# A change to a kernel

A Trainium2 kernel in raw Bass. Each change is traced through the code before it is run; then its result is given, and at the end why.

## The inputs

From the reference program:

~~~python
D_MODEL = 1024
BATCH = 1
SEQ = 256
DEPTH = 2
N_MEM = 256
ATT_GROUPS = ((128, 1), (512, 4), (2048, 16))
N_ATT_GROUPS = len(ATT_GROUPS)
ATT_HEADS = 4
ATT_HEAD_DIM = 128
ATT_WIDTH = ATT_HEADS * ATT_HEAD_DIM
Q_BLOCK = 128
HGRN_EXPAND = 128
HGRN_WIDTH = D_MODEL
HGRN_HEADS = HGRN_WIDTH // HGRN_EXPAND
HGRN_CHUNK = 64
D_FF = 2816
X_HEADS = 4
X_HEAD_DIM = D_MODEL // X_HEADS
ROPE_THETA = 10000.0
EPS = 1e-6
IN_SIZES = (N_ATT_GROUPS * ATT_WIDTH,) * 3 + (HGRN_WIDTH,) * 4 + (D_MODEL,) * 2
N_IN = sum(IN_SIZES)
HEAD_DIM = 64
D_MIX = D_MODEL
N_HEADS_A = 4
N_HEADS_B = 4
N_HEADS_C = D_MIX // HEAD_DIM - N_HEADS_A - N_HEADS_B
ROPE_DIM = HEAD_DIM // 4
ROPE_THETA_2 = 500000.0
MOBA_BLOCK = 256
MOBA_TOPK = 3
DSA_TOPK = 256
IDX_HEADS = 8
IDX_DIM = 64
N_MOD = 9
RMS_EPS = 1e-6
NEG = -1e30
D_IN = sum(SPLIT_SIZES)
_drawn_inputs = setup_inputs
def setup_inputs(seed=0):
    out = dict(first_inputs(seed))
    for name, value in second_inputs(seed + 1).items():
        if name != "x":
            out[name + "_2"] = value
    return out
def setup_inputs(seed=0):
    import zlib
    import numpy as np
    out = dict(_drawn_inputs(seed))
    spreads = {}
    factors = {'ffn1_norm': 3.086,
     'hgrn_head_norm': 4.608,
     'xattn_norm': 8.0,
     'mem_norm': 7.478,
     'ffn2_norm': 3.87,
     'qk_g_2': 8.0,
     'out_g_2': 4.01}
    for name, (base, spread) in spreads.items():
        noise = np.random.default_rng([zlib.crc32(name.encode()), seed]).standard_normal(out[name].shape)
        drawn = base * np.exp(spread * noise) if base else spread * noise
        out[name] = __import__('jax').numpy.asarray(drawn.astype(out[name].dtype))
    for name, factor in factors.items():
        out[name] = (out[name] * factor).astype(out[name].dtype)
    return out
~~~

## The kernel

This version passes the check below. Parts that the changes do not touch are left out, as marked.

~~~python
from contextlib import ExitStack
import numpy as np
import concourse.bass as bass
from concourse import mybir
F32 = mybir.dt.float32
F32R = mybir.dt.float32r
BF16 = mybir.dt.bfloat16
I32 = mybir.dt.int32
U8 = mybir.dt.uint8
ACT = mybir.ActivationFunctionType
ALU = mybir.AluOpType
AX = mybir.AxisListType
P = 128
T = 256
D = 1024
KD = D // P
DEPTH = 2
D_FF = 2816
CHUNKS = D_FF // T
EPS = 1e-6
GROUPS = ((128, 1), (512, 4), (2048, 16))
NG = len(GROUPS)
HEADS = 4
DH = 128
# ... lines 25 to 30 left out
TILE = 2048
FFN_TILES = 3 * CHUNKS
TWO_PI = 2 * np.pi
FFN_A = 0
MIX = FFN_A + FFN_TILES
# ... lines 36 to 42 left out
X_Q = M_KV1 + 6
X_O = X_Q + 4
FFN_B = X_O + 4
TILES_1 = FFN_B + FFN_TILES
HD = 64
HA, HB, HC = 4, 4, 8
# ... lines 49 to 68 stand in the diff
USES_2 = [(TILES_2 - j + RING - 1) // RING for j in range(RING)]
V1_FFN1, V1_MIX, V1_HEAD, V1_X, V1_MEM, V1_FFN2 = (KD * i for i in range(6))
V1_W = 6 * KD
V2_NORM, V2_OUT, V2_QK, V2_ADA = 0, 3 * KD, 4 * KD, 4 * KD + 4
V2_W = V2_ADA + 72
VEC_1 = 0
VEC_2 = VEC_1 + DEPTH * V1_W
VEC_LB = VEC_2 + DEPTH * V2_W
VEC_FIN = VEC_LB + DEPTH * KD
VEC_C = VEC_FIN + KD
VEC_INV = VEC_C + KD
VEC_W = VEC_INV + 1
# ... lines 81 to 90 left out
RUN = 64
class Chain:
    def __init__(self, eng, sem):
        self.eng, self.sem, self.n = eng, sem, 0
    def __call__(self, ins):
# ... lines 96 to 102 stand in the diff
        def sem(name):
            return ctx.enter_context(nc.semaphore(name))
        ring = sb("ring", [P, RING, TILE])
        x = sb("x", [P, KD, T])
        h = sb("h", [P, KD, T])
        mem = sb("mem", [P, KD, T])
        ffn_x_at = nc.sbuf_base
        qk = sb("qk", [P, 24, T])
        val = sb("val", [P, 2, NG * HEADS * DH])
        ffn_w_at = nc.sbuf_base
        hq = sb("hq", [P, KD, T])
        hk = sb("hk", [P, KD, T])
        hb = sb("hb", [P, KD, T])
        hi = sb("hi", [P, 2, D])
        a_hg = sb("a_hg", [P, HG, 3, P])
        att = sb("att", [P, HEADS, T])
        assert nc.sbuf_base - ffn_w_at == SPLITS * 2 * TILE * 4
        w_hi = nc.alloc_sbuf_tensor_at("w_hi", [P, SPLITS, TILE], F32R, offset=ffn_w_at)
        w_lo = nc.alloc_sbuf_tensor_at("w_lo", [P, SPLITS, TILE], F32R, offset=ffn_w_at + SPLITS * TILE * 4)
# ... lines 122 to 125 left out
        e_buf = [sb("e0", [P, KD, T]), sb("e1", [P, KD, T])]
        prob = [sb("prob0", [P, 9 * P]), sb("prob1", [P, 9 * P])]
        prob_t = sb("prob_t", [P, NG, 3 * P])
        con_sb = sb("con_sb", [P, C_W])
        vec_sb = sb("vec_sb", [P, VEC_W])
        lm = sb("lm", [P, LEVELS, P], U8)
        cos1 = sb("cos1", [P, T])
        sin1 = sb("sin1", [P, T])
        rope_a = sb("rope_a", [P, 2, T])
        rope_b = sb("rope_b", [P, 2, T])
# ... lines 136 to 142 stand in the diff
        small2 = sb("small2", [P, 2 * IDX])
        one = sb("one", [P, 1])
        eps = sb("eps", [P, 1])
        silu_c = sb("silu_c", [P, KD])
# ... lines 147 to 152 stand in the diff
        ident, ones = C(C_ID, P), C(C_ONE, P)
        loaded = [sem(f"slot_loaded{j}") for j in range(RING)]
        first = sem("tile_done")
        s = {"tile_done": first}
        for name in (
            "dve_chain", "act_chain", "pool_chain", "w_hi_ready", "w_lo_ready", "silu_done", "hidden_step", "prod_done", "x_ready", "sq_ready",
            "ss_ready", "var_ready", "rstd_ready", "h_ready", "evac_done", "forget_exp", "forget_ready", "log_ready",
            "cumsum_ready", "decay_arg", "decay_exp", "e_ready", "level_done", "level_used", "a_zeroed", "rot_done",
# ... lines 161 to 167 stand in the diff
            s[name] = sem(name)
        nums = [v.num for v in s.values()]
        layer_sems = range(min(nums), max(nums) + 1)
        S = type("S", (), s)
        def slot_wait(pe, l, block, p, m=0):
            j = p % RING
            if block == 1:
                before = l * (16 * USES_1[j]) + 16 * (p // RING + 1)
            else:
                before = l * (16 * USES_2[j]) + 16 * (DEPTH * USES_1[j] + p // RING + 1)
            pe.wait_ge(loaded[j], before + m * 16 if not isinstance(m, int) else before)
        def block_w(p, k, n):
            return ring[:, p % RING, k * T + n * P:k * T + (n + 1) * P]
        def project(pe, l, block, p, bank, src, m=0, start=True):
            slot_wait(pe, l, block, p, m)
            for n in range(2):
                for k in range(KD):
                    mm = nc.tensor.matmul(ps[:, bank, n * T:(n + 1) * T], block_w(p, k, n), src[:, k, :],
                                          start=(k == 0), stop=(k == KD - 1))
            mm.then_inc(S.tile_done, 1)
        def project_tok(pe, l, block, p, bank, src):
            slot_wait(pe, l, block, p)
# ... lines 190 to 194 left out
            mm.then_inc(S.tile_done, 1)
        def stream_in(sp, l, tiles, base, last_layer):
            full = tiles // RING
            with sp.Fori(1, full) as g:
                for j in range(RING):
                    sp.wait_ge(S.tile_done, g * RING + (j - RING + 1))
                    sp.dma_start(ring[:, j, :], tile_at(g * RING + l * tiles + (base + j))).then_inc(loaded[j], 16)
            for p in range(full * RING, tiles):
                sp.wait_ge(S.tile_done, p - RING + 1)
                sp.dma_start(ring[:, p % RING, :], tile_at(l * tiles + (base + p))).then_inc(loaded[p % RING], 16)
            def ahead(l):
                for j in range(RING):
                    last = (tiles - 1 - j) // RING * RING + j
                    sp.wait_ge(S.tile_done, last + 1)
                    sp.dma_start(ring[:, j, :], tile_at(l * tiles + (base + tiles + j))).then_inc(loaded[j], 16)
# ... lines 210 to 217 left out
        def norm_act(act, chain, n, x_count, sq, src=x, between=None):
            for half in range(2):
                if x_count:
                    act.wait_ge(S.x_ready, x_count)
# ... lines 222 to 228 left out
        def norm_pe(pe, n, sq):
# ... lines 230 to 233 left out
            mm.then_inc(S.ss_ready, 1)
# ... lines 235 to 238 left out
        def rstd_dve(dve, chain, n):
            dve.wait_ge(S.ss_ready, n + 1)
            nc.vector.tensor_scalar(var[:], ps[:, 0, 0:T], 1.0 / D, EPS, ALU.mult, ALU.add).then_inc(S.var_ready, 1)
            dve.wait_ge(S.rstd_ready, n + 1)
            refine(chain, rstd[:], var[:])
        def norm_dve(dve, chain, n, x_count, gain, shift=None, src=x, dst=h, split=False, stats=True, between=None):
            if x_count:
                dve.wait_ge(S.x_ready, x_count)
            for k in range(KD):
                ins = nc.vector.tensor_scalar(dst[:, k, :], src[:, k, :], gain[:, k:k + 1], None, ALU.mult)
            chain(ins)
            if between:
                between()
            if stats:
                rstd_dve(dve, chain, n)
            for half in range(2):
                part = dst[:, 4 * half:4 * half + 4, :]
                ins = nc.vector.tensor_tensor(part, part, rstd[:].unsqueeze(1).broadcast_to([P, 4, T]), ALU.mult)
                if shift is not None:
                    chain(ins)
                    for k in range(4 * half, 4 * half + 4):
                        ins = nc.vector.tensor_scalar(dst[:, k, :], dst[:, k, :], shift[:, k:k + 1], None, ALU.add)
                if split:
                    chain(ins)
                    hi_, lo = (b[:, 4 * half:4 * half + 4, :] for b in (h_hi, h_lo))
                    chain(nc.vector.tensor_copy(hi_, part))
                    ins = nc.vector.tensor_tensor(lo, part, hi_.bitcast(F32), ALU.subtract)
                ins.then_inc(S.h_ready, 1)
        def triple(out, hi_w, lo_w, hi_x, lo_x, start, stop, group=False):
# ... lines 268 to 271 left out
        def ffn_pe(pe, p0, f, n):
            def split_wait(t, m):
                pe.wait_ge(S.w_lo_ready, count(f, t, m))
            def gate_up(i, t, bank, m, inputs=None):
                for which, done in ((0, S.silu_done), (1, S.prod_done)):
                    pe.wait_ge(done, i + (CHUNKS * f + 1))
# ... lines 278 to 286 left out
                    mm.then_inc(S.tile_done, 1)
            def down(i, t, buf, m):
                pe.wait_ge(S.prod_done, i + (CHUNKS * f + 3))
                split_wait(t, m)
                for k in range(2):
                    for d in range(KD):
                        w = slice(k * D + d * P, k * D + (d + 1) * P)
# ... lines 294 to 296 left out
                mm.then_inc(S.tile_done, 1)
            for b in range(4):
                nc.tensor.matmul(ps[:, 4 + b, :], zeros[:, 0:P], zeros[:], start=True, stop=True)
            pe.wait_ge(S.h_ready, 2 * n + 1)
            gate_up(0, 0, 0, 0, inputs=2 * n + 2)
            with pe.Fori(0, CHUNKS // 2) as m:
                for b in range(2):
                    t = 2 + 3 * b
# ... lines 305 to 310 stand in the diff
        def done(p0, t, m):
            return p0 + t + 1 if isinstance(m, int) else m * RING + (p0 + t + 1)
        def first_high(act, l, block, p0, tiles=range(SPLITS)):
            for t in tiles:
                slot_wait(act, l, block, p0 + t)
                nc.scalar.activation(w_hi[:, t, :], ring[:, (p0 + t) % RING, :], ACT.Copy).then_inc(S.w_hi_ready, 1)
        def ffn_act(act, l, block, p0, f):
            def split(t, m):
                if isinstance(m, int) and t >= FFN_TILES:
                    return
                act.wait_ge(S.tile_done, done(p0, t - SPLITS, m))
                slot_wait(act, l, block, p0 + t, m)
                nc.scalar.activation(w_hi[:, t % SPLITS, :], ring[:, (p0 + t) % RING, :],
                                     ACT.Copy).then_inc(S.w_hi_ready, 1)
            def silu(t, b, m):
                act.wait_ge(S.tile_done, done(p0, t, m))
                nc.scalar.activation(g_buf[b], ps[:, b, :], ACT.Silu).then_inc(S.silu_done, 1)
# ... lines 328 to 351 left out
        def ffn_dve(dve, p0, f, split_before):
            def split(t, m):
                low_split(dve, p0, f, t, m)
            def gated(i, t, b, m):
                dve.wait_ge(S.silu_done, i + (CHUNKS * f + 3))
                dve.wait_ge(S.tile_done, done(p0, t, m))
# ... lines 358 to 383 left out
        def residual(dve, p_last, bank, scale):
            for b in range(4):
                dve.wait_ge(S.tile_done, p_last(b) + 1)
                if isinstance(scale, float):
                    part = x[:, 2 * b:2 * b + 2, :].rearrange("p k t -> p (k t)")
                    nc.vector.scalar_tensor_tensor(out=part, in0=ps[:, bank + b, :], scalar=scale, in1=part,
                                                   op0=ALU.mult, op1=ALU.add).then_inc(S.x_ready, 1)
                else:
# ... lines 392 to 395 left out
                    ins.then_inc(S.x_ready, 1)
        with nc.Block() as block:
            @block.sync
            def _(sp):
                sp.dma_start(con_sb[:], con[:, 0:C_W]).then_inc(S.load, 16)
                sp.dma_start(vec_sb[:], vec).then_inc(S.load, 16)
                sp.dma_start(pos_i[:], pos.broadcast_to([P, T])).then_inc(S.load, 16)
                sp.dma_start(e_buf[1][:].rearrange("p k t -> p (k t)")[:, 0:LEVELS * P], lmask).then_inc(S.load, 16)
                sp.dma_start(mem[:], mem_t.rearrange("(k p) t -> p k t", p=P)).then_inc(S.load, 16)
                sp.dma_start(x[:], x_t.rearrange("(k p) t -> p k t", p=P)).then_inc(S.load, 16)
                for j in range(RING):
                    sp.dma_start(ring[:, j, :], stream[j]).then_inc(loaded[j], 16)
                sp.wait_ge(S.load, 96)
            @block.gpsimd
            def _(pool):
                nc.gpsimd.memset(zeros[:], 0.0)
# ... lines 412 to 417 left out
            def _(act):
                chain = Chain(act, S.act_chain)
                act.wait_ge(S.load, 96)
                act.wait_ge(S.vec_ready, 1)
                norm_act(act, chain, 0, 0, e_buf[0], mem)
                act.wait_ge(S.decay_arg, 1)
                nc.scalar.activation(lb[:], lb[:], ACT.Exp).then_inc(S.decay_exp, 1)
# ... lines 425 to 430 stand in the diff
                dve.wait_ge(S.load, 96)
                nc.vector.tensor_copy(lm[:].rearrange("p a b -> p (a b)"),
                                      e_buf[1][:].rearrange("p k t -> p (k t)")[:, 0:LEVELS * P])
                rstd_dve(dve, chain, 0)
                nc.vector.tensor_tensor(mem[:], mem[:], rstd[:].unsqueeze(1).broadcast_to([P, KD, T]), ALU.mult)
                lbv = vec_sb[:, VEC_LB:VEC_LB + DEPTH * KD].rearrange("p (l k) -> p l k", l=DEPTH)
                top = small[:, 0:KD]
                chain(nc.vector.tensor_tensor(top, lbv[:, 0, :], lbv[:, 1, :], ALU.max))
                nc.vector.tensor_tensor(lb[:], lbv, top.unsqueeze(1).broadcast_to([P, DEPTH, KD]),
                                        ALU.subtract).then_inc(S.decay_arg, 1)
                dve.wait_ge(S.decay_exp, 1)
                chain(nc.vector.tensor_tensor(top, lb[:, 0, :], lb[:, 1, :], ALU.add))
                chain(nc.vector.reciprocal(top, top))
                chain(nc.vector.tensor_tensor(lb[:], lb[:], top.unsqueeze(1).broadcast_to([P, DEPTH, KD]), ALU.mult))
                chain(nc.vector.tensor_tensor(lb[:, 1, :], lb[:, 0, :], lb[:, 1, :], ALU.add))
# ... lines 446 to 454 left out
                for table, quarter in ((sin1, 0.0), (cos1, 0.25)):
# ... lines 456 to 458 left out
                    chain(nc.vector.scalar_tensor_tensor(out=table[:], in0=turn, scalar=-c1, in1=ang,
                                                         op0=ALU.mult, op1=ALU.add))
                    for c in (c2, c3):
                        chain(nc.vector.scalar_tensor_tensor(out=table[:], in0=turn, scalar=-c, in1=table[:],
                                                             op0=ALU.mult, op1=ALU.add))
                    chain(nc.vector.tensor_scalar(table[:], table[:], quarter * TWO_PI, None, ALU.add))
                    pi = float(np.nextafter(np.float32(np.pi), np.float32(0)))
# ... lines 466 to 473 left out
            v = buf[:].rearrange("p k (g two c) -> p (k g) two c", two=2, c=half)
            return v[:, :, 0, :], v[:, :, 1, :]
# ... lines 476 to 483 stand in the diff
                if n >= 3:
                    pe.wait_ge(S.evac_done, n - 2)
# ... lines 486 to 590 left out
            pe.wait_ge(S.o_ready, 1)
# ... lines 592 to 600 left out
            for j in range(2):
                p = M_YA + j
                slot_wait(pe, l, 1, p)
# ... lines 604 to 608 left out
                mm.then_inc(S.tile_done, 1)
# ... lines 610 to 622 left out
            pe.wait_ge(S.x_ready, 8)
# ... lines 624 to 649 left out
            def x_weigh(hd):
                pe.wait_ge(S.pt_ready, HEADS + hd + 1)
                pt = prob_t[:].rearrange("p a b -> p (a b)")
                for dt in range(2):
                    for kt in range(2):
                        c = hd * XHD + dt * P
                        mm = nc.tensor.matmul(ps[:, hd, dt * T:(dt + 1) * T], val[:, kt, c:c + P],
# ... lines 657 to 666 left out
            pe.wait_ge(S.att_ready, 2 * HEADS)
            for b in range(4):
                project(pe, l, 1, X_O + b, 4 + b, e_buf[1])
# ... lines 670 to 681 stand in the diff
                src = ps[:, bank, :]
                if len(out.shape) == 3:
                    src = src.rearrange("p (a t) -> p a t", a=2)
                nc.scalar.activation(out, src, func, scale=scale).then_inc(S.evac_done, 1)
# ... lines 686 to 696 left out
            for i in range(LEVELS + 1):
                for n in (2 * i, 2 * i + 1):
                    dst = qk[:, 2 * n:2 * n + 2, :] if n < 12 else val[:, :, (n - 12) * T:(n - 11) * T]
# ... lines 700 to 790 left out
        def one_dve(dve, l):
            chain = Chain(dve, S.dve_chain)
            dve.sem_inc(S.prod_done, 2)
            chain(nc.vector.tensor_copy(v_now[:, 0:V1_W], vec_sb[:, bass.ds(l * V1_W + VEC_1, V1_W)]))
            chain(nc.vector.tensor_copy(lb_now[:, 1, :], lb[:].rearrange("p l k -> p (l k)")[:, bass.ds(l * KD, KD)]))
            nc.vector.tensor_scalar(lb_now[:, 0, :], lb_now[:, 1, :], -1.0, 1.0, ALU.mult, ALU.add)
            nc.vector.memset(small[:, 15:16], 0.0).then_inc(S.vec_ready, 1)
            norm_dve(dve, chain, 0, 0, v_now[:, V1_FFN1:V1_FFN1 + KD], split=True,
# ... lines 799 to 805 stand in the diff
            for hd in range(HG):
                ins = nc.vector.tensor_scalar(hk[:, hd, :], hk[:, hd, :], lb_now[:, 0, hd:hd + 1],
                                              lb_now[:, 1, hd:hd + 1], ALU.mult, ALU.add)
            chain(ins)
            nc.vector.tensor_scalar(hb[:], hk[:], 2.0 ** -64, None, ALU.max).then_inc(S.forget_ready, 1)
            chain(nc.vector.tensor_scalar(hk[:], hk[:], -1.0, 1.0, ALU.mult, ALU.add))
# ... lines 812 to 815 left out
            nc.vector.tensor_tensor_scan(b_flat, keep, b_flat, 0.0, ALU.mult, ALU.add).then_inc(S.cumsum_ready, 1)
            dve.wait_ge(S.cumsum_ready, 1)
            def args(i):
# ... lines 819 to 825 left out
                if half == 2 * RUN:
                    e = e_buf[i % 2][:].rearrange("p k (c n) -> p k c n", n=RUN)
                    b = hb[:].rearrange("p k (c n) -> p k c n", n=RUN)
                    end = [b[:, :, c, RUN - 1:RUN].broadcast_to([P, KD, RUN]) for c in range(3)]
# ... lines 830 to 833 left out
                    nc.vector.tensor_tensor(e[:, :, 0, :], e[:, :, 0, :], end[1], ALU.add).then_inc(S.decay_arg, 1)
# ... lines 835 to 849 left out
            def gather(i):
                if i == 0:
                    dve.wait_ge(S.a_zeroed, 1)
                for g in range(2):
# ... lines 854 to 857 left out
                    else:
                        src = ps[:, 4 + 2 * g:6 + 2 * g, :].rearrange("p b (a two t) -> p (b a) two t", a=2, two=2)
# ... lines 860 to 884 left out
            nc.vector.tensor_scalar(hq_flat, ps[:, 4:8, :].rearrange("p b t -> p (b t)"), 1.0 / P, EPS,
                                    ALU.mult, ALU.add).then_inc(S.o_var, 1)
# ... lines 887 to 895 left out
            ins.then_inc(S.o_ready, 1)
# ... lines 897 to 926 left out
            for hd in range(HEADS):
                parts = ((ps[:, 4, 0:3 * P], 0, 3 * P),
# ... lines 929 to 934 left out
            for b in range(4):
                dve.wait_ge(S.tile_done, M_YB + b + 1)
                part = e_buf[0][:, 2 * b:2 * b + 2, :].rearrange("p k t -> p (k t)")
                nc.vector.scalar_tensor_tensor(out=part, in0=part, scalar=1.0, in1=ps[:, 4 + b, :],
                                               op0=ALU.add, op1=ALU.mult).then_inc(S.yb_used, 1)
            dve.wait_ge(S.yb_used, 4)
            for j in range(2):
                dve.wait_ge(S.tile_done, M_YA + j + 1)
                part = e_buf[1][:, 4 * j:4 * j + 4, :].rearrange("p k t -> p (k t)")
                nc.vector.scalar_tensor_tensor(out=part, in0=part, scalar=1.0,
                                               in1=ps[:, 2 * j:2 * j + 2, :].rearrange("p b t -> p (b t)"),
                                               op0=ALU.add, op1=ALU.mult).then_inc(S.ya_used, 1)
                dve.wait_ge(S.ya_used, j + 1)
                nc.vector.tensor_tensor(part, part, e_buf[0][:, 4 * j:4 * j + 4, :].rearrange("p k t -> p (k t)"),
                                        ALU.add).then_inc(S.merged, 1)
            residual(dve, lambda b: M_OUT + b, 0, 0.5)
            norm_dve(dve, chain, 2, 8, v_now[:, V1_X:V1_X + KD])
# ... lines 952 to 963 left out
            first_low(dve, FFN_B, 1, range(SPLITS))
            residual(dve, lambda b: X_O + b, 4, 1.0)
# ... lines 966 to 972 stand in the diff
                part = qk[:, 2 * n:2 * n + 2, :]
                pool.wait_ge(S.evac_done, 12 + n + 1)
                if n >= 1:
                    pool.wait_ge(S.rope_done, n)
                nc.gpsimd.tensor_tensor(rope_a[:], part, cos1[:].unsqueeze(1).broadcast_to([P, 2, T]),
# ... lines 978 to 980 left out
                nc.gpsimd.tensor_tensor(part, rope_a[:], rope_b[:], ALU.add).then_inc(S.rope_done, 1)
            pool.wait_ge(S.scores_done, HEADS)
            pool.wait_ge(S.vec_ready, 1)
            for k in range(KD):
# ... lines 985 to 990 stand in the diff
                def _(sp):
                    stream_in(sp, l, TILES_1, 0, False)
# ... lines 993 to 1005 left out
        with nc.Block() as block:
            @block.sync
            def _(sp):
                sp.dma_start(con_sb[:, C_OWN:C_W], con[:, C_OWN + C_NEXT:C_W + C_NEXT]).then_inc(S.load, 16)
                sp.wait_ge(S.load, 16)
            @block.tensor
            def _(pe):
# ... lines 1013 to 1019 stand in the diff
                rstd_dve(dve, Chain(dve, S.dve_chain), 0)
                for k in range(KD):
                    nc.vector.scalar_tensor_tensor(out=x[:, k, :], in0=x[:, k, :],
                                                   scalar=vec_sb[:, VEC_FIN + k:VEC_FIN + k + 1], in1=rstd[:],
# ... lines 1024 to 1032 left out
        m8 = hb[:].rearrange("p k t -> p (k t)")[:, 6 * P:6 * P + 16]
        relu = e_buf[0][:].rearrange("p k t -> p (k t)").rearrange("p (u n) -> p u n", u=4)
        st = a_hg[:].rearrange("p a b c -> p (a b c)").rearrange("p (u n) -> p u n", u=8)
# ... lines 1036 to 1060 stand in the diff
            def tile(n):
                p = Z_QI + n
                if n >= 3:
                    pe.wait_ge(S.evac_done, n - 2)
                if n == 2:
                    slot_wait(pe, l, 2, p)
# ... lines 1067 to 1075 left out
                    mm.then_inc(S.tile_done, 1)
# ... lines 1077 to 1080 left out
            def head_sums(j):
                pe.wait_ge(S.head_sq, j - NORMED + 1)
                pe.wait_ge(S.rot_scaled, j)
                nc.tensor.matmul(ps[:, 3, :], C(C_BD, P),
                                 e_buf[1][:, 2 * (j - NORMED):2 * (j - NORMED) + 2, :].rearrange("p k t -> p (k t)"),
                                 start=True, stop=True).then_inc(S.head_ss, 1)
            def rotate(j):
                at, n = ropes[j]
                if j >= NORMED:
                    pe.wait_ge(S.head_ready, j - NORMED + 1)
# ... lines 1091 to 1109 left out
            for u, (qt, heads) in enumerate(units):
                pe.wait_ge(S.ki_ready, 1)
# ... lines 1112 to 1147 left out
            def sums(c):
# ... lines 1149 to 1154 left out
                nc.tensor.matmul(ps[:, 2, P:T], ones, ll[:, T:3 * P], start=False, stop=True,
# ... lines 1156 to 1158 left out
            def weigh(n, w, v, bank, ready, used, done):
# ... lines 1160 to 1163 left out
                nc.tensor.matmul(ps[r, bank, 0:T], val[:, 0, v:v + HD], w[:, 0:T], start=True, stop=False,
                                 skip_group_check=True)
                nc.tensor.matmul(ps[r, bank, P:T], val[:, 1, v:v + HD], w[:, T:3 * P], start=False, stop=True,
                                 skip_group_check=True).then_inc(done, 1)
            for n in range(HEADS_2 + 1):
# ... lines 1169 to 1176 stand in the diff
                    sums(i)
                    weigh(i, pt2[:, i % 2, :], i * HD, 7, S.pt_ready, S.att_ready, S.pv_done)
                    weigh(i, st[:, 6 + i % 2, :], (HEADS_2 + i) * HD, 3, S.a_ready, S.o_copied, S.o_done)
            for b in range(4):
# ... lines 1181 to 1184 left out
                mm = nc.tensor.matmul(ps[:, 4 + b, :], C(C_BD, P),
                                      e_buf[0][:, 2 * b:2 * b + 2, :].rearrange("p k t -> p (k t)"),
# ... lines 1187 to 1201 stand in the diff
                    pe.wait_ge(S.sq_ready, 5 + k // 4 + 1)
                mm = nc.tensor.matmul(ps[:, 0, 0:T], ones, e_buf[0][:, k, :], start=(k == 0), stop=(k == KD - 1))
            mm.then_inc(S.ss_ready, 1)
        def two_act(act, l):
            chain = Chain(act, S.act_chain)
            act.sem_inc(S.silu_done, 2)
# ... lines 1208 to 1213 stand in the diff
                act.wait_ge(S.tile_done, p + 1)
                src = ps[:, n % 3, :].rearrange("p (a t) -> p a t", a=2)
                if n == 2:
                    nc.scalar.activation(fq[0:HD, 4, :], ps[0:HD, 2, 0:T], ACT.Copy)
                    nc.scalar.activation(w_idx[:], ps[:, 2, T:T + 2 * IDX], ACT.Copy).then_inc(S.evac_done, 1)
                elif n < 2:
                    nc.scalar.activation(fq[:, 2 * n:2 * n + 2, :], src, ACT.Copy).then_inc(S.evac_done, 1)
                elif n < 7:
# ... lines 1222 to 1224 left out
                    nc.scalar.activation(e_buf[1][:, 2 * (n - 3):2 * (n - 3) + 2, :], src,
                                         ACT.Square).then_inc(S.head_sq, 1)
                    nc.scalar.activation(fq[:, at:at + 2, :], src, ACT.Copy).then_inc(S.evac_done, 1)
                elif n < 11:
                    nc.scalar.activation(val[:, :, (n - 7) * T:(n - 6) * T], src, ACT.Copy).then_inc(S.evac_done, 1)
                else:
                    at = 13 + 2 * (n - 11)
                    nc.scalar.activation(fq[:, at:at + 2, :], src, ACT.Copy).then_inc(S.evac_done, 1)
            def head_rstd(j):
                i = j - NORMED
                act.wait_ge(S.head_var, i + 1)
                part = e_buf[1][:, 2 * i:2 * i + 2, :]
                chain(nc.scalar.activation(part, e_buf[0][:, 2 * i:2 * i + 2, :], ACT.Ln))
                nc.scalar.activation(part, part, ACT.Exp, scale=-0.5).then_inc(S.head_rs, 1)
# ... lines 1239 to 1241 left out
            nc.scalar.activation(fq[HD:P, 4, :], fq[0:HD, 4, :], ACT.Copy).then_inc(S.ki_ready, 1)
# ... lines 1243 to 1245 left out
            act.wait_ge(S.head_ready, N_ROPE - NORMED)
# ... lines 1247 to 1296 left out
        def two_dve(dve, l):
            chain = Chain(dve, S.dve_chain)
            dve.sem_inc(S.prod_done, 2)
            chain(nc.vector.tensor_copy(v_now[:], vec_sb[:, bass.ds(l * V2_W + VEC_2, V2_W)]))
# ... lines 1301 to 1326 stand in the diff
                if j >= NORMED:
                    i = j - NORMED
                    vv, rr = (e[:, 2 * i:2 * i + 2, :].rearrange("p k t -> p (k t)") for e in e_buf)
                    dve.wait_ge(S.head_ss, i + 1)
                    nc.vector.tensor_scalar(vv, ps[:, 3, :], 1.0 / HD, EPS, ALU.mult, ALU.add).then_inc(S.head_var, 1)
                    dve.wait_ge(S.head_rs, i + 1)
# ... lines 1333 to 1336 left out
                    nc.vector.scalar_tensor_tensor(out=part, in0=part, scalar=v_now[:, g:g + 1],
                                                   in1=e_buf[1][:, 2 * i:2 * i + 2, :].rearrange("p k t -> p (k t)"),
                                                   op0=ALU.mult, op1=ALU.mult).then_inc(S.head_ready, 1)
# ... lines 1340 to 1342 left out
                nc.vector.tensor_tensor(rope_b[0:r, 0:n, :], ps[0:r, 3, 0:n * T].rearrange("p (a t) -> p a t", a=n),
                                        con_sb[0:r, C_SIN:C_SIN + T].unsqueeze(1).broadcast_to([r, n, T]),
# ... lines 1345 to 1348 left out
            for u, (qt, heads) in enumerate(units):
                dve.wait_ge(S.relu_ready, u + 1)
                part = score[:, 0:P] if qt == 0 else score[:, P:3 * P]
                for i, j in enumerate(heads):
                    w = w_idx[:, qt * IDX + j:qt * IDX + j + 1]
                    src = relu[:, u % 4, unit_cols(qt, i)]
# ... lines 1355 to 1378 left out
            def soften(n):
# ... lines 1380 to 1384 left out
                nc.vector.scalar_tensor_tensor(out=p[:, 0:3 * P], in0=ps[:, 4 + n % 2, 0:3 * P], scalar=HD ** -0.5,
                                               in1=mask, op0=ALU.mult, op1=ALU.add).then_inc(S.scores_read, 1)
# ... lines 1387 to 1397 left out
            for n in range(HEADS_2 + 1):
                if n < HEADS_2:
                    soften(n)
                    dve.wait_ge(S.z_done, n + 1)
                    nc.vector.scalar_tensor_tensor(out=st[:, n % 2, :], in0=ps[:, n % 2, 0:3 * P], scalar=HD ** -0.5,
                                                   in1=C(C_M3, 3 * P), op0=ALU.mult,
                                                   op1=ALU.add).then_inc(S.zm_ready, 1)
# ... lines 1405 to 1408 left out
                    nc.vector.scalar_tensor_tensor(out=st[:, 4 + n % 2, :], in0=st[:, n % 2, :], scalar=0.0,
                                                   in1=st[:, 2 + n % 2, :], op0=ALU.max,
                                                   op1=ALU.add).then_inc(S.l_ready, 1)
# ... lines 1412 to 1420 left out
            nc.vector.tensor_scalar(vv, ps[:, 4:8, :].rearrange("p b t -> p (b t)"), 1.0 / HD, EPS,
                                    ALU.mult, ALU.add).then_inc(S.o_var, 1)
            dve.wait_ge(S.o_rstd, 1)
            refine(chain, rr, vv)
            for k in range(KD):
                ins = nc.vector.scalar_tensor_tensor(out=hk[:, k, :], in0=hk[:, k, :],
# ... lines 1427 to 1443 stand in the diff
                if j >= NORMED:
                    pool.wait_ge(S.head_ready, j - NORMED + 1)
# ... lines 1446 to 1449 left out
                nc.gpsimd.tensor_tensor(rope_a[0:r, 0:n, :], part,
                                        con_sb[0:r, C_COS:C_COS + T].unsqueeze(1).broadcast_to([r, n, T]),
                                        ALU.mult).then_inc(S.pool_chain, 1)
                pool.wait_ge(S.pool_chain, j + 1)
# ... lines 1454 to 1459 stand in the diff
                def _(sp):
                    stream_in(sp, l, TILES_2, DEPTH * TILES_1, True)
# ... lines 1462 to 1524 left out
def by_columns(w):
    n = w.shape[1] // T
    return w.reshape(KD, P, n, T).transpose(2, 1, 0, 3).reshape(n, P, TILE)
def by_ffn(gate, up, down):
    g, u = by_columns(gate), by_columns(up)
    d = down.reshape(CHUNKS, 2, P, D).transpose(0, 2, 1, 3).reshape(CHUNKS, P, TILE)
    tiles = [g[0], u[0]]
    for i in range(1, CHUNKS):
        tiles += [g[i], u[i], d[i - 1]]
    return tiles + [d[CHUNKS - 1]]
def layer_one(a, l):
# ... lines 1536 to 1540 left out
    tiles = by_ffn(gu[:, :D_FF], gu[:, D_FF:], a["ffn1_w_down"][l])
    for part in (fb, qb, ib, q, k, v, og, ga, gb, a["w_hgrn_branch"][l]):
        tiles += list(by_columns(part))
    tiles += list(a["w_att_branch"][l].reshape(HEADS, P, 2, 512).transpose(2, 1, 0, 3).reshape(2, P, TILE))
    kv = list(by_columns(a["xattn_wkv"][l]))
    tiles += kv[:2] + list(by_columns(a["w_mix_out"][l])) + kv[2:]
    tiles += list(by_columns(a["xattn_wq"][l])) + list(by_columns(a["xattn_wo"][l]))
    gu = a["ffn2_w_gu"][l]
    tiles += by_ffn(gu[:, :D_FF], gu[:, D_FF:], a["ffn2_w_down"][l])
    assert len(tiles) == TILES_1
    return tiles
def layer_two(a, l):
# ... lines 1553 to 1555 left out
    part, at = {}, 0
    for name, size in zip(names, sizes):
        part[name] = w[:, at:at + size]
# ... lines 1559 to 1572 stand in the diff
def vectors(a):
    cols = []
    for l in range(DEPTH):
        cols += [columns(a[n][l]) for n in ("ffn1_norm", "mix_norm", "hgrn_head_norm", "xattn_norm", "mem_norm",
                                            "ffn2_norm")]
    for l in range(DEPTH):
        cols += [columns(a["norm_g_2"][l]).reshape(P, 3 * KD), columns(a["out_g_2"][l])]
        cols += [np.concatenate([a["qk_g_2"][l].T] * 2, axis=0)]
        cols += [columns(a["b_ada_2"][l])]
    cols += [columns(a["hgrn_lower_bounds"]).reshape(P, DEPTH * KD), columns(a["final_norm"])]
    cols += [columns(a["c_2"][0])]
    inv = np.float32(10000.0) ** (-np.arange(0, DH, 2, dtype=np.float32) / np.float32(DH))
    cols += [np.concatenate([inv, inv]).astype(np.float32)[:, None]]
    out = np.concatenate(cols, axis=1)
    assert out.shape[1] == VEC_W
    return np.ascontiguousarray(out)
def kernel(**inputs):
    import concourse.bacc as bacc
    from concourse.bass_utils import run_bass_kernel_spmd as run
    a = {k: np.asarray(v) for k, v in inputs.items()}
    tiles = []
    for l in range(DEPTH):
        tiles += layer_one(a, l)
# ... lines 1596 to 1604 stand in the diff
    args = [nc.dram_tensor(n, v.shape, mybir.dt.from_np(v.dtype), kind="ExternalInput").ap()
            for n, v in arrays.items()]
    args.append(nc.dram_tensor("out_t", (D, T), F32, kind="ExternalOutput").ap())
    program(nc, *args)
    r = run(nc, [arrays], core_ids=[0])
    return np.ascontiguousarray(r.results[0]["out_t"].T)[None]
~~~

## The check

Each version is built for the chip and then run in the instruction-level simulator with its race detector on. The run must end, and the outputs must be finite and agree with the reference within bounds. A version can fail by a data race, a semaphore race, a deadlock, NaN or inf, wrong values, a read of memory that it has not written, or a refusal by the build. The simulator fills memory that was never written with NaN and refuses most reads of bytes that still belong to an earlier tile.

## Change 1, to the kernel above

~~~diff
--- before.py
+++ after.py
@@ -49,20 +49,18 @@
 IDX = 8
 ROPE_DIM = 16
 TOPK = min(256, T // 4)
-ADA = 0
-N_FRONT = KD
-N_MID = 3 * KD // 2
-N_LATE = 2 * KD
-FFN_C = ADA + N_FRONT
-ADA_MID = FFN_C + FFN_TILES
-Z_QI = ADA_MID + N_MID
+ADA_TILES = 9 * D // T
+PER_FFN = CHUNKS
+ADA_SLOTS = 4 * DEPTH * PER_FFN
+MODS = 9 * KD
+FFN_C = 0
+Z_QI = FFN_C + FFN_TILES
 Z_KI = Z_QI + 2
 Z_B = Z_KI + 1
 Z_A = Z_B + 2
 Z_V = Z_A + 2
 Z_C = Z_V + 4
-Z_LATE = Z_C + 4
-Z_O = Z_LATE + N_LATE
+Z_O = Z_C + 4
 FFN_D = Z_O + 4
 TILES_2 = FFN_D + FFN_TILES
 USES_1 = [(TILES_1 - j + RING - 1) // RING for j in range(RING)]
@@ -96,7 +94,7 @@
         self.n += 1
         ins.then_inc(self.sem, 1)
         self.eng.wait_ge(self.sem, self.n)
-def program(nc, x_t, mem_t, pos, stream, vec, con, lmask, out):
+def program(nc, x_t, mem_t, pos, stream, ada, vec, con, lmask, out):
     with ExitStack() as ctx:
         def sb(name, shape, dt=F32):
             return ctx.enter_context(nc.sbuf_tensor(name, shape, dt))
@@ -136,7 +134,8 @@
         rstd = sb("rstd", [P, T])
         var = sb("var", [P, T])
         v_now = sb("v_now", [P, V2_W])
-        mod = sb("mod", [P, 72])
+        mod = sb("mod", [P, MODS])
+        mod_sum = sb("mod_sum", [P, 2 * ADA_SLOTS])
         lb = sb("lb", [P, DEPTH, KD])
         lb_now = sb("lb_now", [P, 2, KD])
         small = sb("small", [P, 16])
@@ -147,6 +146,7 @@
         zeros = sb("zeros", [P, 512], BF16)
         pos_i = sb("pos_i", [P, T], I32)
         g_buf = [prob[0][:, 0:512], prob[1][:, 0:512]]
+        ada_acc = val[:].rearrange("p a v -> p (a v)")[:, 0:PER_FFN * T].rearrange("p (u n) -> p u n", n=T)
         ps = ctx.enter_context(nc.psum_tensor("ps", [P, 8, 512], F32))
         def C(at, n):
             return con_sb[:, at:at + n]
@@ -161,7 +161,7 @@
             "rot_scaled", "rope_done", "o_done", "o_copied", "o_ss", "o_var", "o_rstd", "o_ready", "scores_done",
             "scores_read", "max_ready", "exp_ready", "probs_ready", "pt_done", "pt_ready", "pv_done",
             "att_ready", "yb_used", "ya_used", "merged", "mem_ready", "store", "load", "vec_ready",
-            "ada_done", "mod_ready", "head_sq", "head_ss", "head_var", "head_rs", "head_ready", "ki_ready",
+            "ada_loaded0", "ada_loaded1", "ada_step", "ada_done", "ada_summed", "mod_ready", "head_sq", "head_ss", "head_var", "head_rs", "head_ready", "ki_ready",
             "logit_done", "relu_ready", "relu_used", "mask_ready", "z_done", "zm_ready", "soft_ready",
             "l_ready", "cum_done", "arg_ready", "a_ready", "wi_ready", "last",
         ):
@@ -305,6 +305,42 @@
                     gate_up(2 * m + (1 + b), t, (1 + b) % 2, m)
                     down(2 * m + b, t + 2, b, m)
             down(CHUNKS - 1, FFN_TILES - 1, (CHUNKS - 1) % 2, 0)
+        def ada_pool(pool, l, first, done, step, free):
+            def load(i):
+                pool.dma_start(e_buf[(i + 1) % 2][:].rearrange("p k t -> p (k t)"),
+                               ada[bass.ds(l * (2 * PER_FFN) + (first + i), 1)].rearrange("o p n -> p (o n)")
+                               ).then_inc((S.ada_loaded0, S.ada_loaded1)[(i + done) % 2], 16)
+            def product(i):
+                w = e_buf[(i + 1) % 2]
+                pool.wait_ge((S.ada_loaded0, S.ada_loaded1)[(i + done) % 2], 16 * ((done + i) // 2 + 1))
+                at = step + 3 * i
+                nc.gpsimd.tensor_tensor(w[:], w[:], silu_c[:].unsqueeze(2).broadcast_to([P, KD, T]),
+                                        ALU.mult).then_inc(S.ada_step, 1)
+                pool.wait_ge(S.ada_step, at + 1)
+                nc.gpsimd.tensor_tensor(w[:, 0:4, :], w[:, 0:4, :], w[:, 4:8, :], ALU.add).then_inc(S.ada_step, 1)
+                pool.wait_ge(S.ada_step, at + 2)
+                nc.gpsimd.tensor_tensor(w[:, 0:2, :], w[:, 0:2, :], w[:, 2:4, :], ALU.add).then_inc(S.ada_step, 1)
+                pool.wait_ge(S.ada_step, at + 3)
+                nc.gpsimd.tensor_tensor(ada_acc[:, i, :], w[:, 0, :], w[:, 1, :], ALU.add).then_inc(S.ada_done, 1)
+            for i in range(2):
+                free(i)
+                load(i)
+            for i in range(PER_FFN):
+                product(i)
+                if i + 2 < PER_FFN:
+                    pool.wait_ge(S.ada_done, done + i + 1)
+                    load(i + 2)
+        def ada_pe(pe, done):
+            pe.wait_ge(S.ada_done, done + PER_FFN)
+            for i in range(PER_FFN):
+                for n in range(2):
+                    mm = nc.tensor.matmul(ps[:, 1, 2 * i + n:2 * i + n + 1], ada_acc[:, i, n * P:(n + 1) * P],
+                                          ones[:, 0:1], start=True, stop=True)
+            mm.then_inc(S.ada_summed, 1)
+        def ada_dve(dve, l, chain, first, n):
+            dve.wait_ge(S.ada_summed, n)
+            chain(nc.vector.tensor_copy(mod_sum[:, bass.ds(l * (4 * PER_FFN) + 2 * first, 2 * PER_FFN)],
+                                        ps[:, 1, 0:2 * PER_FFN]))
         def count(f, t, m):
             c = FFN_TILES * f + t + 1
             return c if isinstance(m, int) else m * RING + c
@@ -425,6 +461,7 @@
                 act.wait_ge(S.rot_scaled, 1)
                 nc.scalar.activation(sin1[:], sin1[:], ACT.Sin)
                 nc.scalar.activation(cos1[:], cos1[:], ACT.Sin)
+                nc.scalar.activation(silu_c[:], vec_sb[:, VEC_C:VEC_C + KD], ACT.Silu)
             @block.vector
             def _(dve):
                 chain = Chain(dve, S.dve_chain)
@@ -476,8 +513,8 @@
         def one_pe(pe, l):
             norm_pe(pe, 0, e_buf[0])
             ffn_pe(pe, FFN_A, 0, 0)
-            norm_wait = 4
-            pe.wait_ge(S.x_ready, norm_wait)
+            ada_pe(pe, 0)
+            pe.wait_ge(S.x_ready, 4)
             norm_pe(pe, 1, e_buf[0])
             pe.wait_ge(S.h_ready, 4)
             for n in range(12):
@@ -670,12 +707,14 @@
             pe.wait_ge(S.x_ready, 12)
             norm_pe(pe, 3, e_buf[0])
             ffn_pe(pe, FFN_B, 1, 3)
+            ada_pe(pe, PER_FFN)
         def one_act(act, l):
             chain = Chain(act, S.act_chain)
             act.sem_inc(S.silu_done, 2)
             norm_act(act, chain, 0, 0, e_buf[0], between=lambda: first_high(act, l, 1, FFN_A, (0,)))
             first_high(act, l, 1, FFN_A, range(1, SPLITS))
             ffn_act(act, l, 1, FFN_A, 0)
+            act.wait_ge(S.ada_done, PER_FFN)
             norm_act(act, chain, 1, 4, e_buf[0])
             def evac(p, out, bank, func=ACT.Copy, scale=1.0):
                 act.wait_ge(S.tile_done, p + 1)
@@ -799,7 +838,8 @@
                      between=lambda: first_low(dve, FFN_A, 0, (0,)))
             ffn_dve(dve, FFN_A, 0, 1)
             residual(dve, lambda b: FFN_A + FFN_TILES - 1, 4, 0.5)
-            norm_dve(dve, chain, 1, 4, v_now[:, V1_MIX:V1_MIX + KD])
+            norm_dve(dve, chain, 1, 4, v_now[:, V1_MIX:V1_MIX + KD],
+                     between=lambda: ada_dve(dve, l, chain, 0, 1))
             dve.wait_ge(S.evac_done, 4)
             chain(nc.vector.tensor_scalar(hk[:], hk[:], 1.0, None, ALU.add))
             chain(nc.vector.reciprocal(hk[:], hk[:]))
@@ -966,7 +1006,14 @@
             norm_dve(dve, chain, 3, 12, v_now[:, V1_FFN2:V1_FFN2 + KD], split=True)
             ffn_dve(dve, FFN_B, 1, SPLITS)
             residual(dve, lambda b: FFN_B + FFN_TILES - 1, 4, 0.5)
+            ada_dve(dve, l, chain, PER_FFN, 2)
         def one_pool(pool, l):
+            def free_a(i):
+                if i == 1:
+                    pool.wait_ge(S.ss_ready, 1)
+            def free_b(i):
+                pool.wait_ge(S.tile_done, X_O + 4) if i == 0 else pool.wait_ge(S.ss_ready, 4)
+            ada_pool(pool, l, 0, 0, 0, free_a)
             pool.wait_ge(S.x_ready, 4)
             nc.gpsimd.memset(a_hg[:], 0.0).then_inc(S.a_zeroed, 1)
             for n in range(12):
@@ -985,6 +1032,7 @@
                 ins = nc.gpsimd.tensor_scalar(qk[:, 16 + k, :], mem[:, k, :], v_now[:, V1_MEM + k:V1_MEM + k + 1],
                                               1.0, ALU.mult, ALU.mult)
             ins.then_inc(S.mem_ready, 1)
+            ada_pool(pool, l, PER_FFN, PER_FFN, 3 * PER_FFN, free_b)
         with nc.Fori(0, DEPTH) as l:
             with nc.Block() as block:
                 @block.sync
@@ -1013,7 +1061,6 @@
                 norm_pe(pe, 0, e_buf[0])
             @block.scalar
             def _(act):
-                nc.scalar.activation(silu_c[:], vec_sb[:, VEC_C:VEC_C + KD], ACT.Silu)
                 norm_act(act, Chain(act, S.act_chain), 0, 0, e_buf[0])
             @block.vector
             def _(dve):
@@ -1036,25 +1083,13 @@
         pt2 = prob_t
         units = [(0, (0, 2, 4, 6)), (0, (1, 3, 5, 7))] + [(1, hs) for hs in ((0, 2), (1, 3), (4, 6), (5, 7))]
         HEADS_2 = HA + HB
-        LATE_AT = 3 * P
         def unit_cols(qt, i):
             n = P * (qt + 1)
             return slice(i * n, (i + 1) * n)
-        def modulation(pe, l, p0, tiles, bank, at):
-            for j in tiles:
-                slot_wait(pe, l, 2, p0 + j)
-                for n in range(2):
-                    c = at + 2 * j + n
-                    for k in range(KD):
-                        mm = nc.tensor.matmul(ps[:, bank, c:c + 1], block_w(p0 + j, k, n), silu_c[:, k:k + 1],
-                                              start=(k == 0), stop=(k == KD - 1))
-                mm.then_inc(S.tile_done, 1)
         def two_pe(pe, l):
             norm_pe(pe, 0, e_buf[0])
-            modulation(pe, l, ADA, range(N_FRONT), 3, 0)
             ffn_pe(pe, FFN_C, 0, 0)
-            modulation(pe, l, ADA_MID, range(KD // 2), 1, 0)
-            modulation(pe, l, ADA_MID, range(KD // 2, N_MID), 3, 0)
+            ada_pe(pe, 0)
             pe.wait_ge(S.x_ready, 4)
             norm_pe(pe, 1, e_buf[0])
             pe.wait_ge(S.h_ready, 4)
@@ -1169,8 +1204,6 @@
                 if n < HEADS_2:
                     scores(n)
                     sticks(n)
-                if n == 0:
-                    modulation(pe, l, Z_LATE, range(N_LATE // 2), 2, LATE_AT)
                 if n >= 1:
                     i = n - 1
                     flip(i)
@@ -1187,15 +1220,13 @@
                                       start=True, stop=True)
             mm.then_inc(S.o_ss, 1)
             pe.wait_ge(S.arg_ready, HEADS_2)
-            modulation(pe, l, Z_LATE, range(N_LATE // 2, N_LATE), 2, LATE_AT)
             pe.wait_ge(S.o_ready, 1)
             for b in range(4):
-                if b == 2:
-                    pe.wait_ge(S.mod_ready, 1)
                 project(pe, l, 2, Z_O + b, b, hk)
             pe.wait_ge(S.x_ready, 8)
             norm_pe2(pe)
             ffn_pe(pe, FFN_D, 1, 2)
+            ada_pe(pe, PER_FFN)
         def norm_pe2(pe):
             for k in range(KD):
                 if k % 4 == 0:
@@ -1208,6 +1239,7 @@
             norm_act(act, chain, 0, 0, e_buf[0])
             first_high(act, l, 2, FFN_C)
             ffn_act(act, l, 2, FFN_C, 0)
+            act.wait_ge(S.ada_done, PER_FFN)
             norm_act(act, chain, 1, 4, e_buf[0])
             def evac(n):
                 p = Z_QI + n
@@ -1301,26 +1333,30 @@
             rstd_dve(dve, chain, 0)
             first_low(dve, FFN_C, 0, (0,))
             parts = [mod[:, i * KD:(i + 1) * KD] for i in range(9)]
-            def add_bias(group, end, src):
+            def add_bias(group, end):
                 to = slice(group * KD, end * KD)
-                chain(nc.vector.tensor_tensor(mod[:, to], src, v_now[:, V2_ADA + to.start:V2_ADA + to.stop], ALU.add))
+                chain(nc.vector.tensor_tensor(mod[:, to], mod_sum[:, bass.ds(l * MODS + to.start, to.stop - to.start)],
+                                              v_now[:, V2_ADA + to.start:V2_ADA + to.stop], ALU.add))
+            def ada_dve_two(first, n):
+                dve.wait_ge(S.ada_summed, n)
+                chain(nc.vector.tensor_copy(
+                    mod_sum[:, bass.ds(l * (4 * PER_FFN) + (4 * DEPTH * PER_FFN + 2 * first), 2 * PER_FFN)],
+                    ps[:, 1, 0:2 * PER_FFN]))
             def gain(i):
                 chain(nc.vector.scalar_tensor_tensor(out=parts[3 * i + 1], in0=parts[3 * i + 1], scalar=1.0,
                                                      in1=v_now[:, V2_NORM + i * KD:V2_NORM + (i + 1) * KD],
                                                      op0=ALU.add, op1=ALU.mult))
-            dve.wait_ge(S.tile_done, ADA + N_FRONT)
-            add_bias(0, 2, ps[:, 3, 0:2 * KD])
+            add_bias(0, 5)
             gain(0)
+            gain(1)
+            chain(nc.vector.tensor_scalar(parts[2], parts[2], 0.5, None, ALU.mult))
             norm_dve(dve, chain, 0, 0, parts[1], parts[0], split=True, stats=False)
             ffn_dve(dve, FFN_C, 0, 1)
-            dve.wait_ge(S.tile_done, ADA_MID + KD // 2)
-            add_bias(2, 3, ps[:, 1, 0:KD])
-            chain(nc.vector.tensor_scalar(parts[2], parts[2], 0.5, None, ALU.mult))
             residual(dve, lambda b: FFN_C + FFN_TILES - 1, 4, parts[2])
-            dve.wait_ge(S.tile_done, ADA_MID + N_MID)
-            add_bias(3, 5, ps[:, 3, KD:3 * KD])
-            gain(1)
-            norm_dve(dve, chain, 1, 4, parts[4], parts[3])
+            norm_dve(dve, chain, 1, 4, parts[4], parts[3], between=lambda: ada_dve_two(0, 1))
+            add_bias(5, 9)
+            gain(2)
+            chain(nc.vector.tensor_scalar(parts[8], parts[8], 0.5, None, ALU.mult))
             def rope(j):
                 at, n = ropes[j]
                 r = HD if n == 1 else P
@@ -1427,17 +1463,19 @@
                                                      scalar=v_now[:, V2_OUT + k:V2_OUT + k + 1],
                                                      in1=e_buf[1][:, k, :], op0=ALU.mult, op1=ALU.mult)
             ins.then_inc(S.o_ready, 1)
-            dve.wait_ge(S.tile_done, Z_LATE + N_LATE)
-            add_bias(5, 9, ps[:, 2, LATE_AT:LATE_AT + 2 * N_LATE])
-            dve.sem_inc(S.mod_ready, 1)
-            gain(2)
-            chain(nc.vector.tensor_scalar(parts[8], parts[8], 0.5, None, ALU.mult))
             first_low(dve, FFN_D, 1, (0,))
             residual(dve, lambda b: Z_O + b, 0, parts[5])
             norm_dve(dve, chain, 2, 8, parts[7], parts[6], split=True)
             ffn_dve(dve, FFN_D, 1, 1)
             residual(dve, lambda b: FFN_D + FFN_TILES - 1, 4, parts[8])
+            ada_dve_two(PER_FFN, 2)
         def two_pool(pool, l):
+            def free_c(i):
+                if i == 1:
+                    pool.wait_ge(S.ss_ready, 1)
+            def free_d(i):
+                pool.wait_ge(S.o_ready, 1) if i == 0 else pool.wait_ge(S.ss_ready, 3)
+            ada_pool(pool, l, 2 * DEPTH * PER_FFN, 0, 0, free_c)
             for j, (at, n) in enumerate(ropes):
                 r = HD if n == 1 else P
                 part = fq[0:r, at:at + n, :]
@@ -1454,6 +1492,7 @@
                 pool.wait_ge(S.rot_scaled, j + 1)
                 nc.gpsimd.tensor_tensor(part, rope_a[0:r, 0:n, :], rope_b[0:r, 0:n, :],
                                         ALU.add).then_inc(S.rope_done, 1)
+            ada_pool(pool, l, 2 * DEPTH * PER_FFN + PER_FFN, PER_FFN, 3 * PER_FFN, free_d)
         with nc.Fori(0, DEPTH) as l:
             with nc.Block() as block:
                 @block.sync
@@ -1559,14 +1598,11 @@
         at += size
     ki = np.zeros((D, T), w.dtype)
     ki[:, :HD], ki[:, HD:HD + IDX] = part["ki"], part["wi"]
-    ada = list(by_columns(a["w_ada_2"][l]))
-    tiles = ada[:N_FRONT]
-    tiles += by_ffn(a["ffn_w1_2"][l, 0], a["ffn_w3_2"][l, 0], a["ffn_w2_2"][l, 0])
-    tiles += ada[N_FRONT:N_FRONT + N_MID]
+    tiles = by_ffn(a["ffn_w1_2"][l, 0], a["ffn_w3_2"][l, 0], a["ffn_w2_2"][l, 0])
     for w_ in (part["qi"], ki, part["qb"], part["kb"], part["qa"], part["ka"], part["va"], part["vb"],
                part["vc"], part["qc"], part["kc"]):
         tiles += list(by_columns(w_))
-    tiles += ada[N_FRONT + N_MID:] + list(by_columns(a["w_out_2"][l]))
+    tiles += list(by_columns(a["w_out_2"][l]))
     tiles += by_ffn(a["ffn_w1_2"][l, 1], a["ffn_w3_2"][l, 1], a["ffn_w2_2"][l, 1])
     assert len(tiles) == TILES_2
     return tiles
@@ -1596,9 +1632,12 @@
     for l in range(DEPTH):
         tiles += layer_two(a, l)
     con, lm = constants()
+    mods = np.zeros((ADA_SLOTS, P, TILE), np.float32)
+    for l in range(DEPTH):
+        mods[l * ADA_TILES:(l + 1) * ADA_TILES] = by_columns(a["w_ada_2"][l])
     arrays = {
         "x_t": np.ascontiguousarray(a["x"][0].T), "mem_t": np.ascontiguousarray(a["mem"][0].T),
-        "pos": np.ascontiguousarray(a["positions"]), "stream": np.stack(tiles), "vec": vectors(a),
+        "pos": np.ascontiguousarray(a["positions"]), "stream": np.stack(tiles), "ada": mods, "vec": vectors(a),
         "con": con, "lmask": lm,
     }
     nc = bacc.Bacc("TRN2", target_bir_lowering=False, num_devices=1)
~~~

### Trace

1. Hunks in the diff's order.
   - Constants: the ADA tiles leave the block 2 stream. `PER_FFN` = 11, `ADA_TILES` = 36, `ADA_SLOTS` = 88, `MODS` = 72.
   - `program` gains `ada`.
   - Buffers: `mod_sum` is [P,176]; `ada_acc` is a view of `val`.
   - Semaphores: `ada_loaded0`, `ada_loaded1`, `ada_step`, `ada_summed`.
   - New helpers: `ada_pool` (`e_buf`, `silu_c`, `val`), `ada_pe` (bank 1), `ada_dve` (bank 1 to `mod_sum`).
   - `silu_c` moves to the first block.
   - Block 1: the helpers run with both FFNs, and ACT waits before norm 1.
   - Block 2: `modulation` and its waits go, bias and gain move, and `mod_ready` loses both its wait and its increment.
   - Host: tile order, `mods` and the `ada` array.

2. Stream numbering. `FFN_TILES` = 33, so `Z_QI` = 33, `Z_KI` = 35, `Z_B` = 36, `Z_A` = 38, `Z_V` = 40, `Z_C` = 44, `Z_O` = 48, `FFN_D` = 52 and `TILES_2` = 85. The host list is 33 FFN tiles, then qi 2, ki 1, qb 1, kb and qa and ka as before, down to 4 output tiles and 33 more. No ADA tile remains on either side, and `assert len(tiles) == TILES_2` guards the total. Slots use `p % RING` and `USES_2` is derived from the new total, so the shift from `p0` = 8 to 0 is carried through. Block 1 already runs its FFN with `p0` = 0.

3. Does each slot hold the right modulation columns? `by_columns(w_ada)` gives [36,P,2048] with row k*128+p at `[p, k*T+c]`, matching `silu_c[p,k]` broadcast over T. Slot s yields columns 2s and 2s+1, so layer l begins at slot 36l, column 72l, which is `l * MODS`. Block 1 loads `l*22 + first + i`: slots 0..10 and 11..21 for l=0, 22..32 and 33..43 for l=1. Block 2 adds 44: 44..54 and 55..65, then 66..76 and 77..87. DVE destinations `l*44 + 2*first`, plus 88 in block 2, agree. The last ends at 132+22+22 = 176, the width of `mod_sum`. Slots 72..87 are zeros on the host, hence finite.

4. Is every `mod_sum` column written before it is read? Block 2, l=0: `add_bias(0, 5)` reads 0..39 and `add_bias(5, 9)` reads 40..71; block 1 wrote 0..87. Block 2, l=1: `add_bias(0, 5)` reads 72..111, that is slots 36..55; slots 36..43 come from block 1 and 44..65 from block 2 l=0. `add_bias(5, 9)` reads 112..143, slots 56..71. Slots 66..71 are made during this layer's first FFN. `ada_dve_two(0, 1)` stands in the `between` of norm 1 with a chain wait, and `add_bias(5, 9)` follows it. This tight dependence holds.

5. Load semaphores. First pass, `done` = 0: i=0 is `ada_loaded0` at 16, i=1 `ada_loaded1` at 16, i=2 `ada_loaded0` at 32, i=10 `ada_loaded0` at 96. Totals are 96 and 80. Second pass, `done` = 11: i=0 takes index 1 and waits 16*(11//2+1) = 96 = 80+16; i=1 takes index 0 and waits 112 = 96+16; i=10 has 21%2 = 1 and waits 176, the sixth load added to 80. Load i+2 is issued after product i waited for its load, so two DMAs never fill one semaphore together. That meets the Trainium skill's DMA page, where only the full 16 means all data landed.

6. Pool chain. Product i increments `ada_step` at step+3i+1, +2 and +3, each awaited, before the last add increments `ada_done`. Eleven products make 33 = `3 * PER_FFN`, the second pass's base. Reuse of the buffer waits for `done + i + 1`, after the last add's completion. Only SBUF operands appear, legal for GpSimd, and each Pool core touches its own partitions.

7. Is `e_buf` free? `free_a` and `free_c`: `e_buf[1]` is loaded at block start, after the previous block; the lmask staged there is copied to `lm` in the first block. `e_buf[0]` waits for `ss_ready` 1, on the last sum matmul that reads norm 0's squares. ACT overwrites `e_buf[0]` in norm 1 only after `ada_done` 11. `free_b`: `tile_done` at `X_O + 4` follows the projections reading `e_buf[1]`; `ss_ready` 4 is the fourth norm. `free_d`: `o_ready` rides the last k of the product that reads `e_buf[1]`; `ss_ready` 3 is the third norm of block 2. The FFN code printed uses `g_buf`, in `prob`, rather than `e_buf`; lines 358 to 383 are unseen.

8. Does `ada_acc` collide with FFN storage? `val` is 12288 bytes and 11*256*4 = 11264 fit. It lies between `qk` and `ffn_w_at`. The allocations at `ffn_x_at` are in omitted lines 122 to 125. `h_hi` and `h_lo`, if each is sized like `h`, take 16 KiB of `qk`'s 24 KiB; whatever sits beyond is not visible, so no overlap is shown. In attention, `val`'s readers are the weighing matmuls, before `X_O` in block 1 and before `o_ready` in block 2. After the FFN, `val` is rewritten by ACT only behind later `tile_done` values, issued by PE after `ada_pe`; the TensorE page states that matmuls complete in program order.

9. Bank 1. Can ACT still read it as `ada_pe` writes? The final `down(10)` waits `prod_done` 13 (f=0), including the primed 2. Gated(10) waits `silu_done` 13, which follows silu(9) on bank 1 in the ACT FIFO. DVE's own gated(9) also precedes. The same arithmetic plus 11 holds for f=1. `ada_pe` writes 22 single columns, each a one-matmul start/stop group; by the PSUM page `start` clears bits and leaves other columns' data. DVE reads exactly these 22 after `ada_summed`. Meanwhile norm 1 uses bank 0 and residual banks 4 to 7. Projections wait for `h_ready` 4, given after DVE's chained copy. The second reads come last in the block.

10. Could the new waits cycle? Pool needs only norm 0's `ss_ready`, issued ahead of FFN work. PE and ACT wait for `ada_done` 11, then DVE for `ada_summed`. DVE's residual precedes that wait and needs `tile_done` 33, reached before `ada_pe`. For the second FFN Pool waits on `X_O + 4` or `o_ready`, then a norm sum, none needing Pool's second pass. No cycle is formed.

11. Removed waits. `mod_ready` protected the late columns in bank 2, now gone; `arg_ready` and `o_ready` still precede the output projections. The DVE waits on ADA tiles belonged to PSUM reads now replaced by `mod_sum` reads. `parts[8]` and `parts[7]` are scaled once each, and `parts[2]` before residual.

12. `silu_c` has its own buffer, is written after `S.load` 96 in the first block and read by Pool in later blocks. `arrays` order matches the `program` signature. The new semaphores are in `s`, inside `layer_sems`; the clearing lines are omitted. SBUF grows by 704 bytes; the total cannot be formed because `C_W` is hidden.

13. Weighing: no fault was found in the printed lines. The riskiest new access is `ada_acc` over `val` while the FFN runs, with `o_ready` and `tile_done` at `X_O + 4` closing the attention reads; the hidden FFN allocation leaves some doubt. The timeliness of slots 66..71 is closed by `between=lambda: ada_dve_two(0, 1)` ahead of `add_bias(5, 9)`. The forecast is that the version passes.

Verdict before the run: it passes the check (chance of passing: 84 in 100).

### Result

The version failed with a semaphore race.

~~~text
SemaphoreRace: Pool (I-4630) drains, which waits for semaphore $157 ada_loaded0 to reach 352, the software DGE's count for the DMAs it queued on it, but the semaphore is at 176 after being decremented or cleared without a dma_reset: on hardware Pool is still waiting (dma_reset the semaphore before clearing it).
~~~

## Trying a fix

The message says that Pool's drain expects `ada_loaded0` at 352, the software DGE's running count, but finds 176 after a clear without `dma_reset`. Pool issues 22 loads per layer pass through `ada_pool`: six plus five use `ada_loaded0`, so one pass adds 176 and two add 352. The change put both load semaphores into `s`, hence into `layer_sems`, which the left-out loop lines likely clear between passes. The clear restarts the semaphore but not the DGE's count. The repair needs both semaphores outside that range, as `loaded` already is, and waits on running totals. Loads run in slot order, `l * 22 + first + i`, so the wait is `l * 176 + 16 * ((first + i) // 2 + 1)`. `ada_loaded1` has the same slip. Both blocks share these lines.

~~~diff
--- before.py
+++ after.py
@@ -153,4 +153,5 @@
         ident, ones = C(C_ID, P), C(C_ONE, P)
         loaded = [sem(f"slot_loaded{j}") for j in range(RING)]
+        ada_loaded = [sem(f"ada_loaded{j}") for j in range(2)]
         first = sem("tile_done")
         s = {"tile_done": first}
@@ -162,5 +163,5 @@
             "scores_read", "max_ready", "exp_ready", "probs_ready", "pt_done", "pt_ready", "pv_done",
             "att_ready", "yb_used", "ya_used", "merged", "mem_ready", "store", "load", "vec_ready",
-            "ada_loaded0", "ada_loaded1", "ada_step", "ada_done", "ada_summed", "mod_ready", "head_sq", "head_ss", "head_var", "head_rs", "head_ready", "ki_ready",
+            "ada_step", "ada_done", "ada_summed", "mod_ready", "head_sq", "head_ss", "head_var", "head_rs", "head_ready", "ki_ready",
             "logit_done", "relu_ready", "relu_used", "mask_ready", "z_done", "zm_ready", "soft_ready",
             "l_ready", "cum_done", "arg_ready", "a_ready", "wi_ready", "last",
@@ -310,8 +311,8 @@
                 pool.dma_start(e_buf[(i + 1) % 2][:].rearrange("p k t -> p (k t)"),
                                ada[bass.ds(l * (2 * PER_FFN) + (first + i), 1)].rearrange("o p n -> p (o n)")
-                               ).then_inc((S.ada_loaded0, S.ada_loaded1)[(i + done) % 2], 16)
+                               ).then_inc(ada_loaded[(first + i) % 2], 16)
             def product(i):
                 w = e_buf[(i + 1) % 2]
-                pool.wait_ge((S.ada_loaded0, S.ada_loaded1)[(i + done) % 2], 16 * ((done + i) // 2 + 1))
+                pool.wait_ge(ada_loaded[(first + i) % 2], l * (16 * PER_FFN) + 16 * ((first + i) // 2 + 1))
                 at = step + 3 * i
                 nc.gpsimd.tensor_tensor(w[:], w[:], silu_c[:].unsqueeze(2).broadcast_to([P, KD, T]),
~~~

Neither load semaphore is cleared now, so the DGE's count and the semaphore rise together, to 704 each over 88 loads. Parity stays fixed, since 22 loads per pass is even. Block 2 starts at slot 44 and waits for 368, which is 352 plus 16. The semaphore count and SBUF are unchanged. The risks are an expression in a Pool wait, and block 2, which the run had likely not reached. Chance of passing: 80 in 100.

The patched version passed the check.

The pass confirms that running totals on uncleared semaphores satisfy Pool's drain and the kernel's waits, block 2 included. The patch cures the fault and gives up neither overlap nor any part of the change. Which left-out lines clear the range was a guess, marked "likely", though the message reports a clear. The two semaphores were patched together, so `ada_loaded1` was not tested alone. The patched version was not run on a chip.

## Why change 1 failed

The rule that decides comes from the message: the software DGE keeps its own count of what it queued on a semaphore, and a clear or decrement of the semaphore without a `dma_reset` leaves that count standing, so on hardware Pool would still be waiting (not run). The Trainium skill's DMA page asks for a dedicated semaphore that is 0 at first use.

Before the change, the printed loads were all issued from `sp`, and the ring's semaphores `loaded` were allocated before `first`, outside the cleared range.

The trace in hindsight. Step 12 went wrong. It noted "The new semaphores are in `s`, inside `layer_sems`; the clearing lines are omitted" and stopped there. Step 5 checked the counts within one layer, correctly, but did not ask what happens to them in the next.

The printed code showed the clear indirectly. The waits `16 * ((done + i) // 2 + 1)` carry no `l`, so they guard a second layer's loads only if the semaphore is cleared. By contrast, `slot_wait` adds `l * (16 * USES_1[j])`. Asking who else counts these increments would have led to the software DGE, since Pool issues these loads.

Step 13's ranking of `ada_acc` as the riskiest access missed this. The address and buffer arithmetic of steps 3, 4 and 7 is not contradicted: the patched version keeps it and passed.

To carry over. When a change adds DMAs issued from Pool in a kernel that clears or decrements semaphores, as a loop may on each trip, check whether their completion semaphore is among those. If it is, keep it out of them with waits that accumulate over trips, or apply the `dma_reset` that the message names.
